# A change to a kernel

A Trainium2 kernel in raw Bass. Each change is traced through the code before it is run; then its result is given, and at the end why.

## The inputs

From the reference program:

~~~python
D_MODEL = 1024
BATCH = 1
SEQ = 256
DEPTH = 2
MEM_LEN = 256
CONV_DIM = 512
CONV_WIDTH = 3
MLA_HEADS = 8
QK_NOPE_DIM = 64
QK_ROPE_DIM = 32
V_HEAD_DIM = 64
Q_RANK = 384
KV_RANK = 256
ROPE_BASE = 10000.0
Q_BLOCK = 128
XATTN_HEADS = 4
XATTN_HEAD_DIM = D_MODEL // XATTN_HEADS
N_EXPERTS = 64
TOP_K = 8
N_GROUPS = 8
TOPK_GROUPS = 4
EXPERT_DIM = 256
SHARED_DIM = 256
ROUTE_SCALE = 2.5
LN_EPS = 1e-5
RMS_EPS = 1e-6
DEEPNORM_ALPHA = (2 * DEPTH) ** 0.25
DEEPNORM_BETA = (8 * DEPTH) ** -0.25
IN_SPLIT_SIZES = (CONV_DIM, CONV_DIM, CONV_DIM, Q_RANK, KV_RANK, QK_ROPE_DIM, D_MODEL, D_MODEL)
IN_DIM = 3 * CONV_DIM + Q_RANK + KV_RANK + QK_ROPE_DIM + 2 * D_MODEL
kernel_name = 'hybrid_conv_mla_memxattn_moe_deepnorm'
~~~

The reference program's inputs, by name, type and shape:

~~~text
x: float32 [1, 256, 1024]
mem: float32 [1, 256, 1024]
positions: int32 [1, 256]
w_in: float32 [2, 1024, 4256]
w_conv: float32 [2, 3, 1, 512]
w_conv_out: float32 [2, 512, 1024]
q_norm: float32 [2, 384]
w_uq: float32 [2, 384, 768]
kv_norm: float32 [2, 256]
w_uk: float32 [2, 256, 512]
w_uv: float32 [2, 256, 512]
w_attn_out: float32 [2, 512, 1024]
w_mix_out: float32 [2, 1024, 1024]
ln1_g: float32 [2, 1024]
ln1_b: float32 [2, 1024]
w_xq: float32 [2, 1024, 1024]
w_xk: float32 [2, 1024, 1024]
w_xv: float32 [2, 1024, 1024]
w_xo: float32 [2, 1024, 1024]
ln2_g: float32 [2, 1024]
ln2_b: float32 [2, 1024]
w_router: float32 [2, 1024, 64]
router_bias: float32 [2, 64]
w_gate: float32 [2, 64, 1024, 256]
w_up: float32 [2, 64, 1024, 256]
w_down: float32 [2, 64, 256, 1024]
ws_gate: float32 [2, 1024, 256]
ws_up: float32 [2, 1024, 256]
ws_down: float32 [2, 256, 1024]
ln3_g: float32 [2, 1024]
ln3_b: float32 [2, 1024]
~~~

## The kernel

This version passes the check below. Parts that the changes do not touch are left out, as marked.

~~~python
from contextlib import ExitStack
import numpy as np
import concourse.bass as bass
from concourse import mybir
ALU = mybir.AluOpType
ACT = mybir.ActivationFunctionType
AX_X = mybir.AxisListType.X
F32 = mybir.dt.float32
F32R = mybir.dt.float32r
I32 = mybir.dt.int32
P = 128
D_MODEL = 1024
SEQ = 256
DEPTH = 2
MEM_LEN = 256
# ... lines 16 to 22 left out
V_DIM = 64
# ... lines 24 to 27 left out
X_DIM = D_MODEL // X_HEADS
EXPERTS = 64
TOP_K = 8
GROUPS = 8
TOP_GROUPS = 4
EXPERT_DIM = 256
# ... lines 34 to 39 left out
TT = SEQ // P
KC = D_MODEL // P
BANK = 512
SLOT = KC * BANK
RING = 6
# ... lines 45 to 51 stand in the diff
AHEAD_UNITS = 2
SLOTS = 32
PAIRS = EXPERTS // 2
BATCH = 4
BODY_PAIRS = 2 * BATCH
BODIES = PAIRS // BODY_PAIRS
FIRST_BANKS = (3, 1, 2)
RING_USES = 3 * BODY_PAIRS // UNITS
PADDED = EXPERTS + 2 * BATCH
MASKED = -1e30
FAR = 1e4
TAKEN = 3e30
IN_B, IN_C, IN_H = 0, CONV_DIM, 2 * CONV_DIM
IN_Q = 3 * CONV_DIM
# ... lines 66 to 74 left out
WORK = 4
# ... lines 76 to 93 left out
PAR_LN = PAR_CONV + CONV_WIDTH * (CONV_DIM // P)
# ... lines 95 to 99 left out
def build_trunk(nc, x, mem, positions, w_in, w_conv, w_conv_out, q_norm, w_uq, kv_norm, w_uk, w_uv,
                w_attn_out, w_mix_out, ln1_g, ln1_b, w_xq, w_xk, w_xv, w_xo, ln2_g, ln2_b,
                w_router, router_bias, w_gate, w_up, w_down, ws_gate, ws_up, ws_down, ln3_g, ln3_b, out):
    with ExitStack() as ctx:
        def sb(name, shape, dt=F32):
            return ctx.enter_context(nc.sbuf_tensor(name, shape, dt))
        def sem(name):
            return ctx.enter_context(nc.semaphore(name))
# ... lines 108 to 113 left out
        ident = sb("ident", [P, P])
# ... lines 115 to 117 left out
        earlier = tables[:, (DEPTH + 1) * N_PAR:]
# ... lines 119 to 145 left out
        with (nc.sbuf_tensor("X", [P, TT, D_MODEL], F32) as X, nc.sbuf_tensor("XT", [P, KC, SEQ], F32) as XT,
              nc.sbuf_tensor("arena", [P, 20 * 1024], F32) as arena):
            pass
        with nc.sbuf_tensor("lead", [P, 4 * 1024], F32) as lead_region:
# ... lines 150 to 182 left out
        S = view(6 * K, HEADS, 3 * P)
# ... lines 184 to 201 left out
        def value_cols(l, m, h, c):
            at = h * X_DIM + c * P
# ... lines 204 to 219 left out
        xg = view(2 * K, KC, BATCH, P)
        def gathered(b, c):
            return xg[:, c, :, :] if b == 0 else xg[:, c % 2::2, c // 2, :]
        def gathered_pair(b, c, k):
# ... lines 224 to 230 stand in the diff
        mask = view(0, 3 * P)
        mem_sb = view(0, TT, D_MODEL)
        ang = view(2 * K, 8, TT * HALF_ROPE)
        par_rows = view(4 * K, P)
        work = [ctx.enter_context(nc.psum_tensor(f"work{b}", [P, BANK], F32)) for b in range(WORK)]
# ... lines 236 to 252 left out
        memory_taken = sem("memory_taken")
        slot_loaded = [sem(f"slot_loaded{s}") for s in range(UNITS + 1)]
# ... lines 255 to 258 left out
        pool_order = sem("pool_order")
        x_hi_ready = sem("x_hi_ready")
        x_split_ready = sem("x_split_ready")
# ... lines 262 to 268 stand in the diff
        squares_ready = sem("squares_ready")
        qk_ready = sem("qk_ready")
        conv_ready = sem("conv_ready")
# ... lines 272 to 291 left out
        gate_up_done = sem("gate_up_done")
        silu_ready = sem("silu_ready")
        hid_ready = sem("hid_ready")
        gated_filled = sem("gated_filled")
        gated_ready = sem("gated_ready")
# ... lines 297 to 301 left out
        gather_ready = [sem("gather_ready_a"), sem("gather_ready_b")]
# ... lines 303 to 308 left out
        def alone(eng, s, value):
            eng.wait_ge(s, value)
            eng.sem_inc(passed, 1)
# ... lines 312 to 332 left out
        def wait_filled(eng, l, stage, i=0):
            b, n = job(stage, i)
            eng.wait_ge(filled[b], l * BANK_USES[b] + n)
            return work[b]
        def wait_taken(eng, l, stage, count=None, first=0):
            last = {}
            for i in range(first, JOBS[stage] if count is None else first + count):
                b, n = job(stage, i)
# ... lines 341 to 348 stand in the diff
            return j is None and q == BODY_PAIRS - 1
        def in_ring(l, n):
            return n % LONG if n < LONG_ENDS[l] else (n - LONG_ENDS[l]) % UNITS
        def order_of(l, j, m):
            n = j * 3 * BODY_PAIRS + m
            return n + AHEAD_UNITS if l < DEPTH - 1 and j >= AHEAD_AT else n
        def ahead_order(i):
            return AHEAD_AT * 3 * BODY_PAIRS + i
# ... lines 357 to 368 left out
        def snap(eng, value):
            return value if isinstance(value, int) else eng.snap(value)
        def chunks(slot, k, n, at=0):
# ... lines 372 to 378 left out
        def _(sp):
            m2 = mem.rearrange("o s d -> (o s) d")
            sp.sem_inc(slot_loaded[0], 16)
# ... lines 382 to 394 left out
            def sources(name, l, s):
                if name in by_feature or name[:-1] in square:
                    if name in by_feature:
                        at, n = by_feature[name]
# ... lines 399 to 414 left out
                if name in ("conv_out", "attn_out"):
                    w = layer_of(w_conv_out if name == "conv_out" else w_attn_out, l)
                    v = w.rearrange("(k p) n -> p k n", p=P)
                    dst = chunks(s, 4, D_MODEL)
                    return [(dst[:, 0:2], v[:, 0:2]), (dst[:, 2:4], v[:, 2:4])]
                if name in ("mix0", "mix1", "xo0", "xo1"):
                    at = BANK * int(name[-1])
                    w = layer_of(w_mix_out if name[:3] == "mix" else w_xo, l)
                    v = w[:, at:at + BANK].rearrange("(k p) n -> p k n", p=P)
                    dst = chunks(s, KC, BANK)
# ... lines 425 to 450 left out
            def load_ln(l, g, b, which):
                sp.wait_ge(ln_applied, l * 3 + which + 1)
                for j, w in ((0, g), (1, b)):
                    sp.dma_start(gb[:, j, :], w[bass.ds(l, 1)].rearrange("o d -> (o d)").partition_broadcast(P)
                                 ).then_inc(ln_loaded, 16)
            e_gate = w_gate.rearrange("l e (p k) f -> (l e) p k f", k=KC)
            e_up = w_up.rearrange("l e (p k) f -> (l e) p k f", k=KC)
            e_down = w_down.rearrange("l e (p k) d -> (l e) p k d", k=2)
            def wait_unit_read(m, pairs, halves):
                q, part = divmod(m - UNITS, 3)
# ... lines 461 to 468 stand in the diff
                    if l < DEPTH - 1 and last == ahead_order(i):
                        alone(sp, memory_filled, 2 * i + 2)
                        return
                if l < DEPTH - 1 and last > ahead_order(0):
                    last -= AHEAD_UNITS
                q, part = divmod(last, 3)
# ... lines 475 to 482 stand in the diff
                for n, name in enumerate(LOADS):
                    s = n % RING
                    if n < RING:
                        wait_unit_read(UNITS * RING_USES + s, base * BODY_PAIRS, base * (2 * BODY_PAIRS))
                    else:
                        wait_read(l, n - RING)
                    if name == "down_router" and late_down(l):
                        b, k = job("xv", JOBS["xv"] - 1)
                        alone(sp, filled[b], l * BANK_USES[b] + k)
                    if name == "xq1":
                        load_ln(l, ln1_g, ln1_b, 0)
                    for i, (dst, src) in enumerate(sources(name, l, s)):
                        if l == 0 and n == 0 and i == 0:
                            sp.dma_start(dst, src).then_inc(first_half_loaded, 16)
                        else:
                            sp.dma_start(dst, src).then_inc(slot_loaded[s], 16)
# ... lines 499 to 510 stand in the diff
                            dst = unit[u][:, i * SLOT // 2 + k * D_MODEL:i * SLOT // 2 + (k + 1) * D_MODEL]
                            src = e_down[bass.ds(pair_first + i, 1), :, k:k + 1, :].rearrange("o p k d -> (o p) (k d)")
                            sp.dma_start(dst, src).then_inc(landed, 16)
# ... lines 514 to 540 stand in the diff
                        if m == DOWN_AHEAD and j == 0 and i < down_halves_ahead(l):
                            landed = early_down_loaded
                        sp.dma_start(dst, src).then_inc(landed, 16)
                def load_lead(pair_first):
                    b, n = job("shared", 1)
                    alone(sp, filled[b], l * BANK_USES[b] + n)
# ... lines 547 to 564 stand in the diff
                load_unit(6, first[2], 0)
                b, n = job("xoT", X_HEADS - 1)
                alone(sp, filled[b], l * BANK_USES[b] + n)
                if l > 0:
                    load_unit(UNITS, first[UNITS // 3], 0, (0,))
                load_unit(7, first[2], 0, (0,))
                for m in (2, 3):
                    wait_read(l, len(LOADS) - RING + m)
                    load_unit(m, first[m // 3], 0)
# ... lines 574 to 582 left out
                sp.sem_inc(slot_loaded[DOWN_AHEAD], 16 * down_halves_ahead(l))
                load_unit(DOWN_AHEAD, first[DOWN_AHEAD // 3], 0, range(down_halves_ahead(l), 2))
                def load_body(body, pair_firsts):
                    pairs, halves = snap(sp, (body + 1) * BODY_PAIRS), snap(sp, (body + 1) * (2 * BODY_PAIRS))
                    for m in range(UNITS * RING_USES):
                        wait_unit_read(m, pairs, halves)
                        load_unit(m, pair_firsts[m // 3])
                def load_ahead(i, w):
                    n = ahead_order(i)
                    wait_place_read(l, n, base)
                    dst = unit[in_ring(l, n)].rearrange("p (k n) -> p k n", k=KC)
                    src = layer_of(w, l + 1)[:, BANK:2 * BANK].rearrange("(p k) n -> p k n", k=KC)
                    for half in range(2):
                        ks = slice(half * KC // 2, (half + 1) * KC // 2)
                        sp.dma_start(dst[:, ks], src[:, ks]).then_inc(slot_loaded[in_ring(l, n)], 16)
                def firsts(i):
                    return [l * EXPERTS + i * (2 * BODY_PAIRS) + 2 * q for q in range(BODY_PAIRS)]
                for j in range(LONG_BODIES):
# ... lines 601 to 603 left out
                    for m in range(0 if j else LONG, UNITS * RING_USES):
                        wait_place_read(l, order_of(l, j, m), base)
                        if j == 0 and m == LONG:
                            sp.sem_inc(slot_loaded[in_ring(l, m)], 16)
# ... lines 608 to 624 left out
            for half in range(2):
                cols = slice(half * BANK, (half + 1) * BANK)
                sp.wait_ge(layer_done, half + 2)
                sp.dma_start(out_tiles[:, 1, cols], X[:, 1, cols]).then_inc(out_stored, 16)
            sp.wait_ge(out_stored, 48)
        @block.gpsimd
        def _(pool):
# ... lines 632 to 652 left out
            pool.sem_inc(ln_applied, 1)
            def inverse_root(dst, src, ready):
                pool.tensor_tensor(dst, src, minus_half[:, :], ALU.pow).then_inc(ready, 1)
# ... lines 656 to 701 left out
        def _(pe):
# ... lines 703 to 721 left out
            def wait_load(uses, name):
                n = LOADS.index(name)
                pe.wait_ge(slot_loaded[n % RING], snap(pe, (uses + (n // RING + 1)) * 32))
# ... lines 725 to 731 left out
            def wait_job(l, stage, i):
                bank, n = job(stage, i)
                if n > seen.get(bank, -1):
                    pe.wait_ge(taken[bank], l * BANK_USES[bank] + n)
                    seen[bank] = n
            def in_order(l, stage):
                def arrived(k):
                    if k % 2 == 0:
                        wait_job(l, stage, k // 2)
                return arrived
            def tile_arrives(l, stage, t):
                def arrived(k):
                    if k % (KC // 2) == 0:
                        wait_job(l, stage, 2 * t + k * 2 // KC)
# ... lines 746 to 752 stand in the diff
            def write_whole(bank):
                for k in range(BANK // P):
                    pe.matmul(moe_sum[bank][:, k * P:(k + 1) * P], ident_r[:, :], ident_r[:, :],
# ... lines 756 to 758 left out
            for bank in range(1, 4):
                write_whole(bank)
# ... lines 761 to 793 left out
            def by_feature(l, stage, i, src, weights, at=0, arrived=None, count=2):
                w = open_job(l, stage, i)
                k = weights.shape[1]
                for m in range(count):
                    cols = slice(at + m * P, at + (m + 1) * P)
# ... lines 799 to 807 left out
            for l in range(DEPTH):
# ... lines 809 to 931 left out
                if l > 0:
                    pe.wait_ge(memory_taken, 2 * AHEAD_UNITS * l)
# ... lines 934 to 1027 left out
                def gather(c, bank):
                    dst = work[bank][:, :].rearrange("p (k t s) -> p k t s", t=TT, s=SLOTS)
                    for t in range(TT):
                        src = sel[:, :, :, t, :].rearrange("p k e s -> p (k e) s")
                        for part in (x_hi, x_lo):
                            mm = pe.matmul(dst[:, :, t, :], part[:, t, c * P:(c + 1) * P], src,
                                           start=(part is x_hi), stop=(part is x_lo))
                    mm.then_inc(gather_filled[c % 2], 1)
                def transpose_gated(bank):
                    for k in range(BATCH):
                        mm = pe.transpose(work[bank][:, k * P:(k + 1) * P],
                                          sel_gate[:, k, :, :, :].rearrange("p e t s -> p (e t s)"), ident[:, :])
                    mm.then_inc(gated_filled, 1)
# ... lines 1041 to 1047 left out
                def gather_first(batch, between=None):
                    pe.wait_ge(sel_ready, snap(pe, batch + (l + 1)))
                    for c in range(KC):
                        if c >= 3:
                            pe.wait_ge(gather_ready[(c - 3) % 2], snap(pe, batch * (KC // 2) + ((c - 3) // 2 + 1)))
                        gather(c, FIRST_BANKS[c % 3])
                        if c == 0 and between:
                            between()
                        if c == 4:
                            pe.wait_ge(sel_gate_ready, snap(pe, batch + (l + 1)))
                            transpose_gated(0)
                    pe.wait_ge(gated_ready, snap(pe, batch + 1))
                gather_first(snap(pe, base * 2))
                def scatter(b, k, order):
                    for part in (out_hi, out_lo):
                        for q, half in order:
                            rows = slice(q * SLOTS, (q + 1) * SLOTS)
                            mm = pe.matmul(moe_sum[2 * (q % TT) + half][:, :], selT[rows, b, k, :],
                                           part[rows, half * BANK:(half + 1) * BANK],
                                           start=False, stop=False, skip_group_check=True)
                    return mm
                def scatter_straight(b, k, pairs):
                    for half in range(2):
                        pe.wait_ge(hi_ready[half], pairs)
                        pe.wait_ge(lo_ready[half], pairs)
                    scatter(b, k, ((0, 0), (1, 0), (2, 1), (3, 1))).then_inc(straight_done, 1)
                def scatter_crossed(b, k, pairs):
                    pe.wait_ge(straight_done, pairs)
                    scatter(b, k, ((2, 0), (3, 0), (0, 1), (1, 1))).then_inc(scattered, 1)
                def expert_body(body, j=None):
                    loaded = [snap(pe, units_used(u, l, base, body, j) * 32) for u in (0, RING, UNITS)]
                    pairs = snap(pe, body * BODY_PAIRS)
                    batch = snap(pe, body * 2)
                    selections = snap(pe, body * 2 + l)
                    if j is None:
                        pieces = snap(pe, (body + ((DEPTH - 1 - l) * LONG_BODIES + 1)) * 32)
                        pe.wait_ge(gather_ready[0], snap(pe, batch * (KC // 2)))
                        pe.wait_ge(gated_ready, batch)
                        def finish_last():
                            scatter_straight(1, BATCH - 1, pairs)
                            scatter_crossed(1, BATCH - 1, pairs)
                        gather_first(batch, finish_last)
                    for q in range(BODY_PAIRS):
                        b, k = q // BATCH, q % BATCH
                        early = b == 0 or gathers_on(j)
                        scatters = q > 0 or j not in (0, None)
                        def wait_unit(m):
# ... lines 1095 to 1133 stand in the diff
                            if k == 1:
                                pe.wait_ge(selT_ready, batch + (b + 1))
                            scatter_straight((b - (k == 0)) % 2, (k - 1) % BATCH, pairs + q)
                        if early:
                            if k == 0:
                                pe.wait_ge(sel_ready, selections + (b + 2))
                            pe.wait_ge(gather_ready[0], (batch + (b + 1)) * (KC // 2) + k)
                            if k == 3:
                                pe.wait_ge(gated_ready, batch + (b + 2))
                            if l < DEPTH - 1 and j == AHEAD_AT and q == 0:
                                pe.wait_ge(memory_taken, 2 * AHEAD_UNITS)
                            gather(2 * k, 3)
                            gather(2 * k + 1, 2)
                        pe.wait_ge(hid_ready, pairs + (q + 1))
                        for c in range(2):
                            mm = pe.transpose(work[0][:, c * P:(c + 1) * P], hid[:, c::2], ident[:, :])
                        mm.then_inc(hidT_filled, 1)
                        if scatters:
                            scatter_crossed((b - (k == 0)) % 2, (k - 1) % BATCH, pairs + q)
                        pe.wait_ge(hidT_ready, pairs + (q + 1))
                        wd_unit = wait_unit(3 * q + 2)
                        if 3 * q + 2 == DOWN_AHEAD and j == 0:
                            pe.wait_ge(early_down_loaded, (16, 48)[l])
                        if in_pieces(q, j):
                            wd = wd_unit.rearrange("p (e k n) -> p e k n", e=2, k=2)
                            for c in range(2):
                                if c == 1:
                                    pe.wait_ge(last_rows_loaded, pieces)
                                for half in range(2):
                                    for e in range(2):
                                        rows = slice(e * TT * SLOTS, (e + 1) * TT * SLOTS)
# ... lines 1165 to 1170 left out
                        for half in range(2):
                            w = work[1 + half]
                            if half == 1 and early:
                                pe.wait_ge(gather_ready[1], (batch + (b + 1)) * (KC // 2) + (k + 1))
                            for c in range(2):
                                for e in range(2):
                                    rows = slice(e * TT * SLOTS, (e + 1) * TT * SLOTS)
                                    wd = wd_unit.rearrange("p (e k n) -> p e k n", e=2, k=2)
                                    mm = pe.matmul(w[rows, :], hidT[:, c, rows], wd[:, e, c, half * BANK:(half + 1) * BANK],
                                                   start=(c == 0), stop=(c == 1))
                            mm.then_inc(down_filled[half], 1)
                        if k == 2 and early:
                            pe.wait_ge(sel_gate_ready, selections + (b + 2))
                            pe.wait_ge(gather_ready[0], (batch + (b + 1)) * (KC // 2) + (k + 1))
                            transpose_gated(3)
                def memory_ahead():
                    weights = []
                    for i in range(AHEAD_UNITS):
                        u, n = in_ring(l, ahead_order(i)), uses_of(l, ahead_order(i))
                        credit = DENSE_USES if u < RING else DEPTH
                        pe.wait_ge(slot_loaded[u], (credit + n) * 32)
                        weights.append(unit[u].rearrange("p (k n) -> p k n", k=KC))
                        for part in range(2):
                            bank = (0, 3)[part]
                            if i == 0 and bank == 3:
                                pe.wait_ge(gather_ready[0], (base + AHEAD_AT) * 2 * (KC // 2) + KC // 2)
                            if i == 1:
                                pe.wait_ge(memory_taken, part + 1)
                            if i == 0:
                                for m in range(2):
                                    cols = slice((2 * part + m) * P, (2 * part + m + 1) * P)
                                    mm = accumulate(work[bank][:, m * SEQ:(m + 1) * SEQ],
                                                    [(weights[0][:, c, cols], memT[:, c, :]) for c in range(KC)])
                            else:
                                mm = accumulate(work[bank][:, :],
                                                [(memT[:, c, part * P:(part + 1) * P], weights[1][:, c, :])
                                                 for c in range(KC)])
                            mm.then_inc(memory_filled, 1)
                    pe.wait_ge(memory_taken, 2 * AHEAD_UNITS - 1)
# ... lines 1210 to 1225 left out
        def _(act):
# ... lines 1227 to 1229 left out
            for at, w in ((PAR_Q, q_norm), (PAR_KV, kv_norm), (PAR_CONV, w_conv.rearrange("l w o d -> l (w o d)"))):
                v = w.rearrange("l (c p) -> l c p", p=P)
                for n in range(DEPTH):
                    first = n * PAR_LN + at
                    act.dma_start(par_rows[first:first + v.shape[1], :], v[n]).then_inc(small_loaded, 16)
# ... lines 1235 to 1283 left out
            for l in range(DEPTH):
# ... lines 1285 to 1348 left out
                for h in range(X_HEADS):
                    act.wait_ge(xmax_ready, l * X_HEADS + (h + 1))
                    w = wait_filled(act, l, "xscores", h)
                    for t in range(TT):
                        cols = slice(t * MEM_LEN, (t + 1) * MEM_LEN)
# ... lines 1354 to 1380 left out
                for t in range(TT):
# ... lines 1382 to 1386 left out
                    act.activation(shared_act[:, :, t * P:(t + 1) * P], w[:, 0:2 * P].rearrange("p (m t) -> p m t", m=2),
                                   ACT.Silu).then_inc(shared_act_ready, 1)
                    if t == 0:
                        seed(0)
                def take_gather(b, c, bank, count):
                    act.wait_ge(gather_filled[c % 2], count)
                    act.copy(gathered(b, c), work[bank][:, :].rearrange("p (k n) -> p k n", k=BATCH)
                             ).then_inc(gather_ready[c % 2], 1)
                def take_gated(bank, count):
                    act.wait_ge(gated_filled, count)
                    act.copy(gated, work[bank][:, :].rearrange("p (k t) -> p k t", k=BATCH)).then_inc(gated_ready, 1)
                def gather_first(batch):
                    for c in range(0, KC, 2):
                        take_gather(0, c, FIRST_BANKS[c % 3], snap(act, batch * (KC // 2) + (c // 2 + 1)))
                        if c == 2:
                            take_gated(0, snap(act, batch + 1))
                    act.wait_ge(selT_ready, snap(act, batch + 1))
                    act.wait_ge(slot_gate_ready, snap(act, batch + 1))
                def expert_body(body, j):
                    pairs = snap(act, body * BODY_PAIRS)
                    halves = snap(act, body * (2 * BODY_PAIRS))
                    batch = snap(act, body * 2)
                    if j is None:
                        gather_first(batch)
# ... lines 1411 to 1417 stand in the diff
                        act.activation(hid, work[0][:, 0:EXPERT_DIM], ACT.Silu).then_inc(silu_ready, 1)
                        if early:
                            for i in range(2):
                                take_gather(1 - b, 2 * k + i, 3 - i, (batch + (b + 1)) * (KC // 2) + (k + 1))
                        for half in range(2):
                            act.wait_ge(down_filled[half], pairs + (q + 1 + BODY_PAIRS * half))
                            act.copy(out_hi[:, half * BANK:(half + 1) * BANK], work[1 + half][:, :]
                                     ).then_inc(hi_ready[half], 1)
                        if k == 2 and early:
                            take_gated(3, batch + (b + 2))
                gather_first(snap(act, base * 2))
                with act.Fori(0, LONG_BODIES - 1) as i:
                    expert_body(act.snap(base + i), 0)
                if l < DEPTH - 1:
                    for i in range(2 * AHEAD_UNITS):
                        act.wait_ge(memory_filled, i + 1)
                        w = work[(0, 3)[i % 2]][:, :]
                        if i < 2:
                            ins = act.copy(xkT[:, KC // 2 + 2 * i:KC // 2 + 2 * i + 2, :],
                                           w.rearrange("p (m t) -> p m t", m=2))
                        else:
                            ins = act.copy(xV_ahead[:, i - 2, :], w)
                        ins.then_inc(memory_taken, 1)
                expert_body(snap(act, base + (LONG_BODIES - 1)), LONG_BODIES - 1)
                act.reg_mov(more, 1)
                act.reg_mov(start, LONG_BODIES)
                with act.Fori(0, more) as r:
                    with act.Fori(start, BODIES) as i:
                        expert_body(act.snap(base + r * BODIES + i), None)
# ... lines 1447 to 1453 left out
        def _(dve):
# ... lines 1455 to 1459 left out
            dve.tensor_copy(ident_r[:, :], ident[:, :]).then_inc(ident_r_ready, 1)
# ... lines 1461 to 1467 left out
            for t in range(TT):
                for half in range(2):
                    cols = slice(half * BANK, (half + 1) * BANK)
                    dve.tensor_copy(XN[:, t, cols], X[:, t, cols]).then_inc(norm_ready[half], 1)
# ... lines 1472 to 1578 left out
            for l in range(DEPTH):
# ... lines 1580 to 1786 left out
                def take_gated(b, count):
                    dve.wait_ge(gated_ready, count)
                    dve.tensor_scalar(selT[:, b, :, :], gated, 0.0, None, ALU.is_gt).then_inc(selT_ready, 1)
                    dve.tensor_reduce(slot_gate[:, b, :], gated, AX_X, ALU.add).then_inc(slot_gate_ready, 1)
                def take_gather(b, c, bank, count):
                    dve.wait_ge(gather_filled[1], count)
                    dve.tensor_copy(gathered(b, c), work[bank][:, :].rearrange("p (k n) -> p k n", k=BATCH)
                                    ).then_inc(gather_ready[1], 1)
# ... lines 1795 to 1814 left out
                for n in range(2, P // SLOTS):
                    then(dve.tensor_scalar(busiest[:, 2:3], busiest[:, 0:1], float(n * SLOTS), None, ALU.is_gt))
# ... lines 1817 to 1819 left out
                then(dve.scalar_tensor_tensor(out=bodies_f[:, 1:2], in0=busiest[0:1, 1:2], scalar=float(BODIES),
                                              in1=bodies_f[:, 0:1], op0=ALU.mult, op1=ALU.add))
                tell(dve.tensor_copy(bodies[:, l + 1:l + 2], bodies_f[:, 1:2]), routing_ready, l + 1)
# ... lines 1823 to 1828 stand in the diff
                    if j is None:
                        upcoming = [bass.ds(dve.snap(i * (4 * BATCH) + (b + 1) * 2 * BATCH, min_val=0,
                                                     max_val=PADDED - 2 * BATCH), 2 * BATCH) for b in range(2)]
                        gather_first(batch)
                    for q in range(BODY_PAIRS):
                        b, k = q // BATCH, q % BATCH
                        early = b == 0 or gathers_on(j)
                        if k == 0:
                            dve.wait_ge(gather_filled[1], (batch + (b + 1)) * (KC // 2))
# ... lines 1838 to 1843 stand in the diff
                        dve.wait_ge(hidT_filled, pairs + (q + 1))
                        dve.tensor_copy(hidT, work[0][:, 0:2 * P].rearrange("p (c s) -> p c s", c=2)
                                        ).then_inc(hidT_ready, 1)
                        if k == 1:
                            build_gated(upcoming[b], selections + (b + 2))
                        for half in range(2):
                            cols = slice(half * BANK, (half + 1) * BANK)
                            dve.wait_ge(hi_ready[half], pairs + (q + 1))
                            dve.tensor_tensor(out_lo[:, cols], work[1 + half][:, :], out_hi[:, cols].bitcast(F32),
                                              ALU.subtract).then_inc(lo_ready[half], 1)
                        if k == 2 and early:
                            take_gated(1 - b, batch + (b + 2))
                with dve.Fori(0, LONG_BODIES - 1) as i:
# ... lines 1857 to 1860 left out
                with dve.Fori(0, more) as r:
# ... lines 1862 to 1864 left out
                    dve.wait_ge(sel_gate_ready, (base + (r + 1) * BODIES) * 2 + (l + 1))
# ... lines 1866 to 1870 left out
                dve.wait_ge(scattered, done * BODY_PAIRS)
# ... lines 1872 to 1876 left out
def kernel(**inputs):
# ... lines 1878 to 1883 left out
    for name in _INS:
        a = _np.ascontiguousarray(inputs[name])
        arrays[f"in_{name}"] = a
        args.append(nc.dram_tensor(f"in_{name}", a.shape, _mybir.dt.from_np(a.dtype), kind="ExternalInput").ap())
    args.append(nc.dram_tensor("out_0", inputs["x"].shape, _mybir.dt.float32, kind="ExternalOutput").ap())
# ... lines 1889 to 1891 left out
~~~

## The check

Each version is built for the chip and then run in the instruction-level simulator with its race detector on. The run must end, and the outputs must be finite and agree with the reference within bounds. A version can fail by a data race, a semaphore race, a deadlock, NaN or inf, wrong values, a read of memory that it has not written, or a refusal by the build. The simulator fills memory that was never written with NaN and refuses most reads of bytes that still belong to an earlier tile.

## Change 1, to the kernel above

~~~diff
--- before.py
+++ after.py
@@ -45,7 +45,6 @@
 UNITS = 8
 LONG = UNITS + 1
 LONG_BODIES = 3
-LEAD = KC // 4
 LONG_ENDS = (26, 72)
 AHEAD_AT = 2
 DOWN_AHEAD = 5
@@ -224,7 +223,7 @@
             return xg[:, c, k, :] if b == 0 else xg[:, 2 * k + c % 2, c // 2, :]
         ahead = view(6 * K, UNITS - RING, SLOT)
         unit = [ring[:, u, :] if u < RING else ahead[:, u - RING, :] for u in range(UNITS)] + [arena[:, 0:SLOT]]
-        lead = lead_region[:, :].rearrange("p (w n) -> p w n", w=2)[:, :, 0:2 * LEAD * EXPERT_DIM]
+        lead = lead_region[:, :].rearrange("p (w n) -> p w n", w=2)[:, :, 0:SLOT // 4]
         hid = hidden[:, 0:EXPERT_DIM]
         hidT = hidden[:, EXPERT_DIM:].rearrange("p (c s) -> p c s", c=2)
         gated = hidden[:, :].rearrange("p (k t) -> p k t", k=BATCH)
@@ -262,7 +261,7 @@
         lead_loaded = sem("lead_loaded")
         next_half_loaded = sem("next_half_loaded")
         early_down_loaded = sem("early_down_loaded")
-        last_quarter_loaded = sem("last_quarter_loaded")
+        last_up_loaded = sem("last_up_loaded")
         last_rows_loaded = sem("last_rows_loaded")
         shared_gate_read = sem("shared_gate_read")
         seeded = sem("seeded")
@@ -341,8 +340,6 @@
                 last[b] = n
             for b, n in last.items():
                 eng.wait_ge(taken[b], l * BANK_USES[b] + n)
-        def in_halves(q, j):
-            return q < 3 if j == 0 else q >= BATCH if j is None else False
         def gathers_on(j):
             return j is not None and j < LONG_BODIES - 1
         def in_pieces(q, j):
@@ -461,8 +458,7 @@
                 if part == 2:
                     alone(sp, down_filled[1], snap(sp, pairs + (q + 1)))
                 else:
-                    split = q >= 0 and in_halves(q, None)
-                    alone(sp, gate_up_done, snap(sp, halves + (2 * q + (part if split else 1) + 1)))
+                    alone(sp, gate_up_done, snap(sp, halves + (2 * q + part + 1)))
             def wait_place_read(l, n, base):
                 last = max(i for i in range(n) if in_ring(l, i) == in_ring(l, n))
                 for i in range(AHEAD_UNITS):
@@ -475,8 +471,7 @@
                 if part == 2:
                     alone(sp, down_filled[1], snap(sp, (base + 1) * BODY_PAIRS + (q + 1)))
                 else:
-                    split = in_halves(q % BODY_PAIRS, q // BODY_PAIRS)
-                    alone(sp, gate_up_done, snap(sp, (base + 1) * (2 * BODY_PAIRS) + (2 * q + (part if split else 1) + 1)))
+                    alone(sp, gate_up_done, snap(sp, (base + 1) * (2 * BODY_PAIRS) + (2 * q + part + 1)))
             more, start = sp.alloc_register("sp_rounds"), sp.alloc_register("sp_start")
             base = 0
             for l in range(DEPTH):
@@ -499,12 +494,13 @@
                     if l == 0 and n == 0:
                         sp.dma_start(X[:, :, :], x2.rearrange("(t p) d -> p t d", p=P)).then_inc(x_loaded, 16)
                 load_ln(l, ln2_g, ln2_b, 1)
-                def load_last_quarters(u, pair_first):
-                    for k, landed in ((2, slot_loaded[u]), (3, last_quarter_loaded)):
+                def load_up_in_turn(u, pair_first):
+                    for k, landed in ((0, slot_loaded[u]), (1, last_up_loaded)):
                         for i in range(2):
-                            dst = unit[u][:, i * SLOT // 2:(i + 1) * SLOT // 2].rearrange("p (e k n) -> p e k n", e=2, k=2)
-                            src = (e_gate, e_up)[i][bass.ds(pair_first, 2), :, k * (KC // 4):(k + 1) * (KC // 4), :]
-                            sp.dma_start(dst[:, :, k - 2, :], src.rearrange("e p k f -> p e (k f)")).then_inc(landed, 16)
+                            at = i * SLOT // 2 + k * SLOT // 4
+                            src = e_up[bass.ds(pair_first + i, 1), :, k * (KC // 2):(k + 1) * (KC // 2), :]
+                            sp.dma_start(unit[u][:, at:at + SLOT // 4], src.rearrange("o p k f -> (o p) (k f)")
+                                         ).then_inc(landed, 16)
                 def load_rows_in_turn(u, pair_first):
                     for k, landed in ((0, slot_loaded[u]), (1, last_rows_loaded)):
                         for i in range(2):
@@ -514,27 +510,14 @@
                 def load_unit(m, pair_first, j=None, experts=range(2)):
                     u, (q, part) = place_of(l, m, j)[0], divmod(m, 3)
                     if in_pieces(q, j) and part == 1:
-                        load_last_quarters(u, pair_first)
+                        load_up_in_turn(u, pair_first)
                         return
                     if in_pieces(q, j) and part == 2:
                         load_rows_in_turn(u, pair_first)
                         return
                     for i in experts:
                         dst = unit[u][:, i * SLOT // 2:(i + 1) * SLOT // 2]
-                        if m == 0 and j == 0:
-                            dst = unit[u][:, (2 + i) * SLOT // 4:(3 + i) * SLOT // 4].rearrange("p (e n) -> p e n", e=2)
-                            src = (e_gate, e_up)[i][bass.ds(pair_first, 2), :, LEAD:KC // 2, :
-                                                    ].rearrange("e p k f -> p e (k f)")
-                        elif part == 2:
-                            dst = dst.rearrange("p (k n) -> p k n", k=2)
-                            src = e_down[bass.ds(pair_first + i, 1)].rearrange("o p k d -> (o p) k d")
-                        elif in_halves(q, j):
-                            dst = dst.rearrange("p (e n) -> p e n", e=2)
-                            src = (e_gate, e_up)[i][bass.ds(pair_first, 2), :, part * (KC // 2):(part + 1) * (KC // 2), :
-                                                    ].rearrange("e p k f -> p e (k f)")
-                        else:
-                            dst = dst.rearrange("p (k n) -> p k n", k=KC)
-                            src = (e_gate, e_up)[i][bass.ds(pair_first + part, 1)].rearrange("o p k f -> (o p) k f")
+                        src = (e_gate, e_up, e_down)[part][bass.ds(pair_first + i, 1)].rearrange("o p k n -> (o p) (k n)")
                         landed = slot_loaded[u]
                         if m == LONG and j == 0 and i == 0:
                             landed = next_half_loaded
@@ -547,18 +530,19 @@
                     alone(sp, x_split_ready, l * TT + 1)
                     alone(sp, seeded, l * TT + 1)
                     for i in range(2):
-                        sp.dma_start(lead[:, i, :].rearrange("p (e n) -> p e n", e=2),
-                                     (e_gate, e_up)[i][bass.ds(pair_first, 2), :, 0:LEAD, :].rearrange("e p k f -> p e (k f)")
+                        sp.dma_start(lead[:, i, :], e_gate[bass.ds(pair_first, 1), :, i * (KC // 2):(i + 1) * (KC // 2), :
+                                                           ].rearrange("o p k f -> (o p) (k f)")
                                      ).then_inc(lead_loaded, 16)
                 first = [l * EXPERTS + 2 * q for q in range(BODY_PAIRS)]
                 for m in (0, 1):
                     wait_read(l, len(LOADS) - RING + m)
-                    load_unit(m, first[0], 0)
+                    load_unit(m, first[0], 0, (1,) if m == 0 else range(2))
                 if l == 0:
                     b, n = job("xscores", X_HEADS - 1)
                     alone(sp, filled[b], l * BANK_USES[b] + n)
                     load_unit(UNITS, first[UNITS // 3], 0, (0,))
                 load_unit(DOWN_AHEAD, first[DOWN_AHEAD // 3], 0, range(down_halves_ahead(l)))
+                sp.sem_inc(slot_loaded[0], 16)
                 load_unit(LONG, first[LONG // 3], 0, (0,))
                 b, n = job("xpT", JOBS["xpT"] - 1)
                 alone(sp, filled[b], l * BANK_USES[b] + n)
@@ -746,7 +730,7 @@
                 return arrived
             pe.sem_inc(gate_up_done, 2 * BODY_PAIRS)
             pe.sem_inc(down_filled[1], BODY_PAIRS)
-            pe.sem_inc(last_quarter_loaded, 32 * DEPTH * LONG_BODIES)
+            pe.sem_inc(last_up_loaded, 32 * DEPTH * LONG_BODIES)
             pe.sem_inc(last_rows_loaded, 32 * DEPTH * LONG_BODIES)
             for u in range(RING, UNITS):
                 pe.sem_inc(slot_loaded[u], 32 * DEPTH)
@@ -1095,39 +1079,27 @@
                             u, n = place_of(l, m, j)
                             pe.wait_ge(slot_loaded[u], loaded[(u >= RING) + (u >= UNITS)] + 32 * n)
                             return unit[u]
-                        halves = in_halves(q, j)
                         leads = q == 0 and j == 0
                         if leads:
                             pe.wait_ge(lead_loaded, (l + 1) * 32)
                         if 3 * q == LONG and j == 0:
                             pe.wait_ge(next_half_loaded, (l + 1) * 16)
-                        arrived = [] if leads else [wait_unit(3 * q + i) for i in range(1 if halves else 2)]
-                        for c in range(KC):
-                            if leads and c == LEAD:
-                                arrived.append(wait_unit(0))
-                            if halves and c == KC // 2:
-                                arrived.append(wait_unit(3 * q + 1))
-                            if in_pieces(q, j) and c == KC * 3 // 4:
-                                pe.wait_ge(last_quarter_loaded, pieces)
-                            if k == 0:
-                                pe.wait_ge(gather_ready[c % 2], (batch + b) * (KC // 2) + (c // 2 + 1))
-                            for e in range(2):
-                                if leads and c < LEAD:
-                                    w = lead.rearrange("p w (e k n) -> p w e k n", e=2, k=LEAD)[:, :, e, c, :]
-                                elif leads and c < KC // 2:
-                                    w = arrived[0][:, SLOT // 2:].rearrange("p (w e k n) -> p w e k n", w=2, e=2, k=LEAD
-                                                                            )[:, :, e, c - LEAD, :]
-                                elif halves:
-                                    w = arrived[c * 2 // KC].rearrange("p (w e k n) -> p w e k n", w=2, e=2, k=KC // 2
-                                                                       )[:, :, e, c % (KC // 2), :]
-                                else:
-                                    w = arrived[e].rearrange("p (w k n) -> p w k n", w=2, k=KC)[:, :, c, :]
-                                rows = slice(e * TT * SLOTS, (e + 1) * TT * SLOTS)
-                                mm = pe.matmul(work[0][rows, :],
-                                               gathered_pair(b, c, k)[:, rows],
-                                               w, start=(c == 0), stop=(c == KC - 1))
-                            if c % (KC // 2) == KC // 2 - 1:
-                                mm.then_inc(gate_up_done, 1)
+                        for part in range(2):
+                            arrived = wait_unit(3 * q + part).rearrange("p (e k n) -> p e k n", e=2, k=KC)
+                            cols = slice(part * EXPERT_DIM, (part + 1) * EXPERT_DIM)
+                            for c in range(KC):
+                                if part == 1 and in_pieces(q, j) and c == KC // 2:
+                                    pe.wait_ge(last_up_loaded, pieces)
+                                if part == 0 and k == 0:
+                                    pe.wait_ge(gather_ready[c % 2], (batch + b) * (KC // 2) + (c // 2 + 1))
+                                for e in range(2):
+                                    w = arrived[:, e, c, :]
+                                    if leads and part == 0 and e == 0:
+                                        w = lead.rearrange("p w (k n) -> p w k n", k=KC // 2)[:, c // (KC // 2), c % (KC // 2), :]
+                                    rows = slice(e * TT * SLOTS, (e + 1) * TT * SLOTS)
+                                    mm = pe.matmul(work[0][rows, cols], gathered_pair(b, c, k)[:, rows], w,
+                                                   start=(c == 0), stop=(c == KC - 1))
+                            mm.then_inc(gate_up_done, 1)
                         if l == DEPTH - 1 and j == 1:
                             add_shared(q // 4, q // 2 % 2, q % 2)
                         if scatters:
@@ -1411,7 +1383,7 @@
                     for q in range(BODY_PAIRS):
                         b, k = q // BATCH, q % BATCH
                         early = b == 0 or gathers_on(j)
-                        act.wait_ge(gate_up_done, halves + 2 * (BODY_PAIRS + q + 1))
+                        act.wait_ge(gate_up_done, halves + 2 * (BODY_PAIRS + q) + 1)
                         if k == 3 and early:
                             act.wait_ge(selT_ready, batch + (b + 2))
                             act.wait_ge(slot_gate_ready, batch + (b + 2))
@@ -1823,6 +1795,7 @@
                 restart()
                 def expert_body(body, i, j):
                     pairs = snap(dve, body * BODY_PAIRS)
+                    halves = snap(dve, body * (2 * BODY_PAIRS))
                     batch = snap(dve, body * 2)
                     selections = snap(dve, body * 2 + l)
                     upcoming = [bass.ds(i * (4 * BATCH) + (b + 1) * 2 * BATCH, 2 * BATCH) for b in range(2)]
@@ -1838,6 +1811,7 @@
                             build_sel(upcoming[b])
                             dve.wait_ge(slot_gate_ready, batch + (b + 1))
                         dve.wait_ge(silu_ready, pairs + (q + 1))
+                        dve.wait_ge(gate_up_done, halves + 2 * (BODY_PAIRS + q + 1))
                         dve.scalar_tensor_tensor(out=hid, in0=hid, scalar=slot_gate[:, b, k:k + 1],
                                                  in1=work[0][:, EXPERT_DIM:2 * EXPERT_DIM],
                                                  op0=ALU.mult, op1=ALU.mult).then_inc(hid_ready, 1)
~~~

### Trace

1. Hunks in order.
- `LEAD` removed; `lead` keeps 1024 floats per w, written as `SLOT // 4` (SLOT = 4096).
- `last_quarter_loaded` renamed `last_up_loaded`; `in_halves` removed.
- `wait_unit_read`, `wait_place_read`: SP waits `gate_up_done` at `2*q + part + 1`.
- `load_up_in_turn`: up weights of the last pair in two k halves; `slot_loaded[u]`, `last_up_loaded`.
- `load_unit`: part 0 is gate, part 1 is up, part 2 is down, expert i in half i of the unit.
- `load_lead`: gate of expert 0 only. Unit 0 gets expert 1 only, plus `sp.sem_inc(slot_loaded[0], 16)`.
- PE: gate group into `work[0][rows, 0:256]`, then up group into `work[0][rows, 256:512]`, one `gate_up_done` increment after each.
- ACT: the Silu wait drops by one count.
- DVE: new `halves`, new wait on `gate_up_done`.

2. Shapes of the loads. `e_gate` is `(l e) p k f` with k = 8, f = 256, so one expert is [128, 2048] floats, which equals `SLOT // 2`. `e_down` has k = 2, d = 1024, also 2048. PE views the unit as `p (e k n)` with e = 2, k = 8, so n = 256 and expert e starts at 2048·e, matching `dst`. The down view `e=2, k=2` gives n = 1024 and the same bytes as before. All three layouts agree.

3. `load_up_in_turn`. Offsets `at = i*2048 + k*1024`: 0, 2048 for k = 0 and 1024, 3072 for k = 1. Source chunks k·4..k·4+3 make 1024 floats. PE reads `arrived[:, e, c, :]` at 2048·e + 256·c, so c = 0..3 lies in the k = 0 pieces (two DMAs, 32 on `slot_loaded[u]`, covered by `wait_unit`) and c = 4..7 in the k = 1 pieces. `pe.wait_ge(last_up_loaded, pieces)` stands at `part == 1` and `c == KC // 2`, before the first such read. Credit and count (32 per call) are unchanged by the rename.

4. The lead. `lead[:, i, :]` takes gate chunks 4i..4i+3 of expert `pair_first`, 1024 floats each. PE indexes `[:, c // 4, c % 4, :]` of `p w k n` with k = 4, n = 256, only for `leads and part == 0 and e == 0`, after `lead_loaded >= (l+1)*32`. Expert 1's gate comes from the upper half of unit 0, loaded by `(1,)`. The lower half of unit 0 is never read in that pair, since `w` is replaced.

5. Count on `slot_loaded[0]`. One DMA gives 16 and `sem_inc` gives 16, a total of 32 as before. Can the bare increment help satisfy an earlier wait? `LOADS` and `wait_read` are left out. Before the increment SP has passed `wait_read(l, len(LOADS) - RING + 0)`, which by its use in the load loop guards the last dense use of slot 0, so PE's dense waits on that slot are behind it. The next value 32 higher needs both the DMA's full 16 and the increment. No fault shows in the printed lines.

6. SP reuse waits. PE pre-adds 16 to `gate_up_done`. With base = 0, j = 0: the gate group of q brings the count to 16 + 2q + 1, the up group to 16 + 2q + 2. `wait_place_read` asks for `16 + 2q + part + 1`: 17 for the gate unit of q = 0, 18 for its up unit, 32 for the up unit of q = 7. In `wait_unit_read`, m = 0 gives `divmod(-8, 3)` = (−3, 1), count `halves − 4`, which is the up group of q = 5 of the previous body: 16 + 16(body−1) + 12 = 16(body+1) − 4 − 16 + 16 − 0. Written out for body = 1: halves = 32, wait 28; up of q = 5 in body 0 gives 16 + 12 = 28. They match.

7. Written-bits of the two groups in one bank. The gate group for e = 0 covers partitions 0–63 and for e = 1 partitions 64–127, separate quadrants. The up group's `start=True` clears bits over the bank for its quadrants. The Trainium skill, PSUM — Partial Sum Buffer, states that this clears bits and leaves data, and that matmuls complete in program order. The gate group has ended by then, so columns 0:256 keep their sums and nothing accumulates on them later. Values survive on this account.

8. ACT's wait. New: `act.wait_ge(gate_up_done, halves + 2 * (BODY_PAIRS + q) + 1)`. Body 0, q = 0: 17, met by the gate group's increment. q = 3: 23, gate group of q = 3. q = 7: 31. The old value for q = 0 was 18, the end of all matmuls into `work[0]`. ACT then may wait on `selT_ready` and `slot_gate_ready` (only k = 3 and early) and runs `act.activation(hid, work[0][:, 0:EXPERT_DIM], ACT.Silu)`.

9. What does PE do after count 17? It passes `wait_unit(3*q + 1)`, a DMA wait, and issues 16 matmuls into `work[0][rows, 256:512]`. Is any wait on `silu_ready` placed before them? The new loop holds only `slot_loaded`, `last_up_loaded` and `gather_ready` waits; `gather_ready` is limited to part 0. PE's next wait that depends on the Silu is `hid_ready`, after the up group. In the other direction, ACT waits for nothing that follows count 18. `work[0]` is `[P, BANK]` fp32, 2 KiB per partition, one bank. So ACT reads columns 0:256 of all 128 partitions while PE writes columns 256:512 of the same bank and the same quadrants, with no semaphore between them.

10. Do disjoint columns excuse it? The Trainium skill, PSUM — Partial Sum Buffer, says two engines on one bank and quadrant collide even at different addresses, that colliding readers get wrong data, and that guarding must go by bank and quadrant. The check counts a PSUM bank conflict as a data race. The pair is unordered at l = 0, j = 0, q = 0 and at every later q.

11. DVE's wait. `halves + 2*(8 + q + 1)` = 18 at q = 0, 32 at q = 7: the up group's end. With `silu_ready` it orders the read of `work[0][:, 256:512]` after both PE and ACT. One PSUM input, one SBUF input and a pointer scalar are legal. The added `snap` takes one more DVE register in the loops; the register total cannot be formed from the printed lines.

12. Removed waits. `wait_unit(0)` at `c == LEAD` now stands at the start of part 0, earlier and stricter; `wait_unit(3q+1)` stands before part 1. Could the earlier wait block? SP issues unit 0's load and the increment before `load_lead` and before any expert wait on `gate_up_done`, needing only dense-stage counts, so no cycle forms. The next gate group's write to `work[0]` follows `hidT_ready`, unchanged.

13. Weighing. Layouts, counts and SP waits close in steps 2–7, 11 and 12. The one open fault is step 9: the Silu read of `work[0]` unordered against the up matmuls in the same bank, present on every schedule from the first expert pair. Wrong values would only follow from it. The forecast is a data race reported as a PSUM bank conflict; a pass needs the detector to judge by columns alone.

Verdict before the run: it fails with a data race (chance of passing: 12 in 100).

### Result

The version failed with a data race.

~~~text
PsumBankConflict: PSUM bank conflict (core 0): Activation READ(work0) and the earlier PE WRITE(work0) both use PSUM bank 0, partitions 0-31, and nothing orders them: the earlier instruction is PE instruction #942 and engine Activation is only synchronized with PE instructions through #933.
Prior Instruction I-2981 :  PE Matmult out=[dt.float32@work0_set+256:[[512, 64], [1, 256]]] in=[dt.float32@ring_set+5120:[[24576, 128], [1, 256]], dt.float32@arena_set+6144:[[20480, 128], [1, 64]]] start_tensor_calc=False stop_tensor_calc=False tile_size=(128, 64) tile_position=(0, 0) 
Current Instruction I-9862 : ACT Activation wait:S[gate_up_done]>=R[Activation_tmp_9859] out=[dt.float32@hidden_set:[[512, 128], [1, 256]]] in=[dt.float32@work0_set:[[512, 128], [1, 256]], 0, 1, 0] func=ActivationFunctionType.Silu  update:S[silu_ready]++1
~~~

## Trying a fix

Steps 8 to 10 found it: I-9862, the Silu read of `work0`, is synchronized through PE #933 only, while I-2981, PE #942, writes `work0_set+256` in bank 0. The lowered ACT wait is the fault; it has to cover the up group's increment.

~~~diff
--- before.py
+++ after.py
@@ -1384,5 +1384,5 @@
                         b, k = q // BATCH, q % BATCH
                         early = b == 0 or gathers_on(j)
-                        act.wait_ge(gate_up_done, halves + 2 * (BODY_PAIRS + q) + 1)
+                        act.wait_ge(gate_up_done, halves + 2 * (BODY_PAIRS + q + 1))
                         if k == 3 and early:
                             act.wait_ge(selT_ready, batch + (b + 2))
~~~

At q = 0 of body 0 the Silu now waits for 18, after the up group, and PE writes `work[0]` again only after `hid_ready`, which follows the Silu. The gate-then-up order, the new unit layouts and the earlier release of gate units stay. No cycle arises, since the up group does not wait for this Silu. The remaining risk is a second fault in the new loads or in `slot_loaded[0]` that the conflict hid. Chance of passing: 87 in 100.

The patched version passed the check.

The pass confirms that restoring the Silu's full count cures the conflict, and that the new loads and counts hold with it in this check; it was not run on a chip. The patch gives up the overlap of the Silu with the up matmuls, while the gate-then-up order, the unit layouts and SP's earlier gate release stay. DVE's added `gate_up_done` wait is now redundant, since `silu_ready` already implies it.

## Why change 1 failed

The deciding rule comes from the Trainium skill, PSUM — Partial Sum Buffer: two engines may not use one bank and quadrant at once, even on disjoint columns. Before the change the Silu's wait for the pair's second increment came after every gate and up matmul. The fault is one that a chip can meet: that page reports a collision error and mostly wrong reads when the accesses overlap (not run on a chip).

The trace in hindsight. The forecast of a data race was right. Steps 9 and 10 decided it, and both hold. The result settles the doubt in step 13: the detector judges by bank and quadrant, not by columns. The patched version keeps the loads, the SP waits and DVE's `halves` as the change wrote them, so its pass supports steps 2–6 and 12, and from step 11 the legal operands and the register total, as far as this check reaches. It does not test the ordering by DVE's new wait, which the patch made redundant. Step 5 rested on the left-out `wait_read` and `LOADS`, and said so.

To carry over. When a change lowers a PSUM reader's wait so that it overlaps later matmuls, list which bank and quadrants those matmuls write; disjoint columns do not separate two engines within one bank and quadrant.
